# A change to a kernel

A Trainium2 kernel in Tile for eight cores. Each change is traced through the code before it is run; then its result is given, and at the end why.

## The inputs

From the reference program:

~~~python
D_MODEL = 1024
BATCH = 1
SEQ = 1024
DEPTH = 2
DEC_BATCH = 1
DEC_SEQ = 512
PAST_LEN = 128
N_META = 16
HEAD_DIM = 64
BLOCK = 128
WINDOW = 128
ROPE_THETA = 10000.0
EPS = 1e-6
NEG_INF = -1e30
A_WIDTH = D_MODEL // 2
A_HEADS = A_WIDTH // HEAD_DIM
A_KV_HEADS = A_HEADS // 4
A_GROUP = A_HEADS // A_KV_HEADS
B_WIDTH = D_MODEL - A_WIDTH
B_VDIM = 2 * HEAD_DIM
B_HEADS = B_WIDTH // B_VDIM
MIX_WIDTH = A_WIDTH + B_WIDTH
A_Q = A_HEADS * HEAD_DIM
A_KV = A_KV_HEADS * HEAD_DIM
B_QK = 2 * B_HEADS * HEAD_DIM
IN_SIZES = (A_Q, A_KV, A_KV, A_WIDTH, B_QK, B_QK, B_WIDTH, B_WIDTH)
IN_WIDTH = A_Q + 2 * A_KV + A_WIDTH + 2 * B_QK + 2 * B_WIDTH
kernel_name = 'hymba_style_window_gqa_diff_attn_encoder'
_drawn_inputs = setup_float32
def setup_float32(seed: int = 0) -> dict:
    key = jax.random.key(0)
    ks = jax.random.split(key, 14)
    f32 = jnp.float32
    return {
        'x_prompt': jax.random.normal(ks[0], (BATCH, SEQ, D_MODEL), f32),
        'x_sample': jax.random.normal(ks[1], (DEC_BATCH, DEC_SEQ, D_MODEL), f32),
        'meta_tokens': jax.random.normal(ks[2], (N_META, D_MODEL), f32),
        'w_in': jax.random.normal(ks[3], (DEPTH, D_MODEL, IN_WIDTH), f32) * D_MODEL ** -0.5,
        'w_out': jax.random.normal(ks[4], (DEPTH, MIX_WIDTH, D_MODEL), f32) * MIX_WIDTH ** -0.5,
        'pre_norm_g': 1.0 + 0.02 * jax.random.normal(ks[5], (DEPTH, D_MODEL), f32),
        'post_norm_g': 1.0 + 0.02 * jax.random.normal(ks[6], (DEPTH, D_MODEL), f32),
        'sink_logits': 0.5 * jax.random.normal(ks[7], (DEPTH, A_HEADS), f32),
        'lambda_q1': 0.1 * jax.random.normal(ks[8], (DEPTH, HEAD_DIM), f32),
        'lambda_k1': 0.1 * jax.random.normal(ks[9], (DEPTH, HEAD_DIM), f32),
        'lambda_q2': 0.1 * jax.random.normal(ks[10], (DEPTH, HEAD_DIM), f32),
        'lambda_k2': 0.1 * jax.random.normal(ks[11], (DEPTH, HEAD_DIM), f32),
        'subln_g': 1.0 + 0.02 * jax.random.normal(ks[12], (DEPTH, B_VDIM), f32),
    }
def setup_float32(seed=0):
    import zlib
    import numpy as np
    out = dict(_drawn_inputs(seed))
    spreads = {}
    factors = {}
    for name, (base, spread) in spreads.items():
        noise = np.random.default_rng([zlib.crc32(name.encode()), seed]).standard_normal(out[name].shape)
        drawn = base * np.exp(spread * noise) if base else spread * noise
        out[name] = __import__('jax').numpy.asarray(drawn.astype(out[name].dtype))
    for name, factor in factors.items():
        out[name] = (out[name] * factor).astype(out[name].dtype)
    return out
def setup_inputs():
    return {k: jnp.asarray(v).astype(jnp.bfloat16) for k, v in setup_float32(0).items()}
~~~

## The kernel

This version passes the check below. Parts that the changes do not touch are left out, as marked.

~~~python
import math
from contextlib import ExitStack
import numpy as np
import ml_dtypes
import concourse.bass as bass
from concourse import mybir
from concourse.libnrt import PhysicalAddress, get_dma_mask_from_physical, logical_to_physical_core_id
F32 = mybir.dt.float32
BF = mybir.dt.bfloat16
ALU = mybir.AluOpType
ACTF = mybir.ActivationFunctionType
AX = mybir.AxisListType
NC8 = ("core_a", "core_b", "hbm")
GROUPS = [list(range(8))]
EPS = 1e-6
T = 196
# ... lines 17 to 35 left out
def _consts():
    ident = np.eye(128, dtype=np.float32)
# ... lines 38 to 62 left out
def emit(tc, ins, outs, tabs, safe, flag):
    tab_d, cst_d, mm_d = tabs
    nc = tc.nc
    V, A, P, G = nc.vector, nc.scalar, nc.tensor, nc.gpsimd
    FS = {"P": 128, "S": 68}
# ... lines 68 to 74 left out
    with tc.sbuf_pool(name="const", bufs=1) as cp, \
# ... lines 76 to 79 left out
        def big(name):
            return pp.tile([128, 2, 512], F32, name=name, tag="big", bufs=2)
        def acc(name, dt=F32):
            return pp.tile([128, 512 if dt == F32 else 1024], dt, name=name, tag="acc", bufs=3)
        def misc(name, dt=F32):
            return pp.tile([128, 512 if dt == F32 else 1024], dt, name=name, tag="misc", bufs=1)
        A.preload_act_table_set(LOADSETS)
        with tc.manual_schedule():
            ends = {}
            def open_gather():
                ends["P"] = wp.tile([128, 8, 1024], BF, name="ea", tag="w_aq")
                ends["S"] = wp.tile([64, 8, 1024], BF, name="eb", tag="w_ag") if safe else wp.tile([128, 4, 1024], BF, name="eb", tag="w_bk")
                shared = [ends["P"][:], ends["S"][:]] + ([] if safe else [oka[:]])
                return stack.enter_context(tc.collective(replica_groups=GROUPS, shared_outs=shared, sems=4))
            def gather(cc, i, src, dst, whole, out):
                if safe:
                    inc = cc.remote_dma_broadcast_einops(whole, src, remote_sem=cc.sems[i], repeat="R p f -> S p R f")
                    cc.wait_inc(cc.sems[i], inc, acquire=[whole])
                    nc.sync.dma_start(out=out, in_=whole)
                    return
                for arm in tc.SwitchCoreId([mybir.EngineType.Pool, mybir.EngineType.SP], n=512):
                    rank = arm.logical % 8
                    first = arm.logical - rank
                    phys = [logical_to_physical_core_id(first + r, arm.node_id_4, trn_type="TRN2") for r in range(8)]
                    masks_ = [get_dma_mask_from_physical(p, phys[0]) for p in phys]
                    pa = PhysicalAddress.from_phys(phys[0], node_id=arm.node_id_4)
                    assert pa.rid == arm.pa.rid and phys[rank] == int(arm) % 128
                    cc.remote_dma(dst(rank), src, remote_sem=cc.sems[i], pid=pa.pnc, routing_id=arm.pa.rid, dma_engine_mask=masks_[rank])
                    if rank == 0:
                        cc.wait_inc(cc.sems[i], sum(bin(m).count("1") for m in masks_), acquire=[whole])
                        nc.sync.dma_start(out=out, in_=whole)
            def check(cc):
# ... lines 112 to 116 left out
                inc = cc.remote_dma_broadcast_einops(oka[:], okm[:], remote_sem=cc.sems[3], repeat="R p f -> S p R f")
                cc.wait_inc(cc.sems[3], inc, acquire=[oka[:]])
# ... lines 119 to 126 left out
            def open_collective(l):
                sndk, sndq, K, ra, rb = {}, {}, {}, {}, {}
                for s in "SP":
                    F = FS[s]
# ... lines 131 to 133 left out
                    ra[s] = dp.tile([F, 8, 64], BF, name=f"ra{s}{l}", tag=f"ra{s}", bufs=1)
                    rb[s] = dp.tile([F, 8, 128], BF, name=f"rb{s}{l}", tag=f"rb{s}", bufs=1)
                F = FS["S"]
# ... lines 137 to 143 left out
                cc = stack.enter_context(tc.collective(replica_groups=GROUPS, shared_outs=shared, sems=15 if l == 0 else 13))
# ... lines 145 to 165 left out
            ident, rot, ones = cst[:, 0:128], cst[:, 128:256], cst[:, 256:384]
# ... lines 167 to 169 left out
            W = {}
# ... lines 171 to 203 left out
            pgb = cp.tile([128, 1024], BF, name="pgb")
            nc.gpsimd.dma_start(out=pgb[:], in_=ins["post_norm_g"][1].partition_broadcast(128))
            epst = cp.tile([128, 2], F32, name="epst")
# ... lines 207 to 235 left out
            PAs = {s: ap.tile([128, FS[s] // 16 if s == "P" else 4, 3, 128], BF, name=f"PA{s}") for s in "PS"}
# ... lines 237 to 242 left out
            for s, x, n in (("S", xb, 68), ("P", xa, 128)):
                F = FS[s]
                newT(xT, "xT", s, 0), newT(hT, "hT", s, 0), newT(sq, "sq", s, 0, 1)
                pt = acc(f"ptx{s}", BF)
                ptv = pt[:, 0:8 * F].rearrange("p (c t) -> p c t", t=F)
# ... lines 248 to 253 left out
            def rsqrt(out, in_, n, nparts=128, tmp=None):
                t = out if tmp is None else tmp
                A.activation(t, in_, ACTF.Ln, bias=epst[0:nparts, 0:1], scale=1.0 / n)
                A.activation(out, t, ACTF.Exp, scale=-0.5)
            sublns = cp.tile([128, 2], F32, name="sublns")
# ... lines 259 to 261 left out
            def small_vectors():
# ... lines 263 to 273 left out
            for l in range(2):
                if l == 0:
                    rstd, cs, rtk, ys = {}, {}, {}, {}
                def prenorm(s, l=l):
                    F = FS[s]
# ... lines 279 to 292 left out
                def proj(out, w, n, s):
                    F = FS[s]
# ... lines 295 to 299 left out
                def rope(src, n, outf, s, name):
                    F = FS[s]
                    raw = dp.tile([128, 4, F], BF, name=name + "raw", tag="raw" + s)
                    A.activation(raw[:, 0:n, :], src, ACTF.Copy)
                    def fin():
                        t1 = dp.tile([128, 4, F], BF, name=name + "t1", tag="t1" + s)
                        t2 = dp.tile([128, 4, F], BF, name=name + "t2", tag="t2" + s)
                        pr = acc(f"{name}rot")
                        prv = pr[:, 0:n * F].rearrange("p (b t) -> p b t", t=F)
                        P.matmul(prv, rot, raw[:, 0:n, :], start=True, stop=True)
                        V.tensor_tensor(t1[:, 0:n, :], raw[:, 0:n, :], cs[s][:, 0, :].unsqueeze(1).to_broadcast([128, n, F]), ALU.mult)
                        V.tensor_tensor(t2[:, 0:n, :], prv, cs[s][:, 1, :].unsqueeze(1).to_broadcast([128, n, F]), ALU.mult)
                        return outf(t1, t2)
                    return fin
                (sndk, sndq, K, ra, rb, sbv, sav, rbv, rav, rvP), cc = opened.pop() if opened else open_collective(l)
                if True:
                    nsem = [0]
                    def a2a(dst, src, pat="R p S f -> S p R f"):
                        sem = cc.sems[nsem[0]]
                        nsem[0] += 1
                        inc = cc.remote_dma_broadcast_einops(dst, src, remote_sem=sem, rearrange=pat)
                        cc.wait_inc(sem, inc, acquire=[dst])
                        return cc.last_trigger
                    done = {}
                    def stage_kv(s):
                        t = proj(big(f"pkv{s}{l}")[:, 0, :], W["kv", l], 2 if s == "S" else 1, s)
                        F = FS[s]
                        def out_ak(t1, t2):
                            akc = dp.tile([128, F], BF, name=f"akc{s}{l}", tag=f"akc{s}", bufs=1)
                            V.tensor_tensor(akc[:], t1[:, 0, :], t2[:, 0, :], ALU.add)
                            V.tensor_copy(sndk[s][0:64, 0:4, :], akc[0:64, :].unsqueeze(1).to_broadcast([64, 4, F]))
                            V.tensor_copy(sndk[s][0:64, 4:8, :], akc[64:128, :].unsqueeze(1).to_broadcast([64, 4, F]))
                            if s == "S":
                                avc = dp.tile([128, F], BF, name=f"avc{l}", tag="avc", bufs=1)
                                V.tensor_tensor(avc[:], t[:, 1, :], rstd[s], ALU.mult)
                                V.tensor_copy(sav[:, 0:4, :], avc[0:64, :].unsqueeze(1).to_broadcast([64, 4, F]))
                                V.tensor_copy(sav[:, 4:8, :], avc[64:128, :].unsqueeze(1).to_broadcast([64, 4, F]))
                                a2a(rav[:], sav[:])
                        return rope(t[:, 0:1, :], 1, out_ak, s, f"ak{s}{l}")
                    def stage_bk(s):
                        t = proj(big(f"pbk{s}{l}")[:, 0, :], W["bk", l], 4, s)
                        def out_bk(t1, t2):
                            V.tensor_tensor(sndk[s][64:128, 0::2, :], t1[0:64], t2[0:64], ALU.add)
                            done["k", s] = V.tensor_tensor(sndk[s][64:128, 1::2, :], t1[64:128], t2[64:128], ALU.add)
                            a2a(K[s][:], sndk[s][:])
                        return rope(t, 4, out_bk, s, f"bk{s}{l}")
                    def stage_q(s, h):
                        nm = "aq" if h == 0 else "bq"
                        t = proj(big(f"pq{h}{s}{l}")[:, 0, :], W[nm, l], 4, s)
                        def out_q(t1, t2):
                            for e in range(2):
                                r = slice(64 * e, 64 * e + 64)
                                done["q" + str(h), s] = V.tensor_tensor(sndq[s][64 * h:64 * h + 64, e::2, :], t1[r], t2[r], ALU.add)
                            r = slice(64 * h, 64 * h + 64)
                            a2a(Q["AB"[h], s][r], sndq[s][r])
                        return rope(t, 4, out_q, s, f"q{h}{s}{l}")
                    def stage_v(s):
                        t = big(f"pv{s}{l}")
                        F = FS[s]
                        if s == "S":
                            tv = proj(t[:, 0, :], W["bv", l], 4, s)
# ... lines 361 to 365 left out
                        def fin():
                            if s == "S":
                                V.tensor_tensor(sbv[:, 0::2, :], tv, rstd[s].unsqueeze(1).to_broadcast([128, 4, F]), ALU.mult)
                                done["v", s] = V.tensor_copy(sbv[:, 1::2, :], sbv[:, 0::2, :])
                                a2a(rbv[:], sbv[:])
                                return
                            sv = sndv[:].rearrange("p (a b) f -> p a b f", b=4)
                            avt = t[:, 1, 0:128].rearrange("p (a d) -> p a d", d=64).unsqueeze(2).to_broadcast([128, 2, 4, 64])
                            A.activation(sv[:, :, :, 129:193], avt, ACTF.Copy, scale=rtk[s])
                            bvt = t[:, 0, :].rearrange("p (a d) -> p a d", d=128)
                            A.activation(sndv[:, 0::2, 0:128], bvt, ACTF.Copy, scale=rtk[s])
                            done["v", s] = V.tensor_copy(sndv[:, 1::2, 0:128], sndv[:, 0::2, 0:128])
                            a2a(rvP[:], sndv[:])
                        return fin
                    gate = {}
                    def stage_gate(s, h):
                        F = FS[s]
                        if h == 0:
                            gate[s] = dp.tile([128, 8, F], BF, name=f"gate{s}{l}", tag=f"gate{s}", bufs=1)
                        t = proj(big(f"pg{h}{s}{l}")[:, 0, :], W["ag" if h == 0 else "bg", l], 4, s)
                        F = FS[s]
                        def fin():
                            z = dp.tile([128, 4, F], BF, name=f"z{s}{l}{h}", tag="z" + s)
                            e = dp.tile([128, 4, F], F32, name=f"e{s}{l}{h}", tag="e" + s, bufs=1)
# ... lines 390 to 400 stand in the diff
                    rvx = ap.tile([128, 640], BF, name=f"rvx{l}", tag="rvx")
                    rax = ap.tile([64, 640], BF, name=f"rax{l}", tag="rax")
                    def unpack(dst, src, n):
                        V.tensor_copy(dst[:, 0:512].rearrange("p (r t) -> p r t", t=64), src[0:n, :, 0:64])
                        V.tensor_copy(dst[:, 512:640].rearrange("p (r t) -> p r t", t=16), src[0:n, :, 52:68])
                    def operands_S():
                        unpack(rax, rav, 64)
                        unpack(rvx, rbv, 128)
                        for j0, n in ((0, 4), (4, 1)):
                            pt = acc(f"pvt{l}{j0}", BF)
                            ptv = pt[:].rearrange("p (c t) -> p c t", t=256)
                            for i in range(n):
                                c = slice(128 * (j0 + i), 128 * (j0 + i) + 128)
                                P.transpose(ptv[:, i, 0:128], rvx[:, c], ident)
                                P.transpose(ptv[:, i, 128:192], rax[:, c], ident[0:64, 0:64])
                            if j0 == 0:
                                A.activation(VBs[:, 0:4, 0:128], ptv[:, :, 0:128], ACTF.Copy)
                                V.tensor_copy(VAs[:, 0:4, 0:64], ptv[:, :, 128:192])
                            else:
                                for i in range(2):
                                    V.tensor_scalar(VBs[:, 4 + i, 0:128], ptv[:, 0, 0:128], vm[:, i:i + 1], None, ALU.mult)
                                    V.tensor_scalar(VAs[:, 4 + i, 0:64], ptv[:, 0, 128:192], vm[:, i:i + 1], None, ALU.mult)
# ... lines 423 to 439 left out
                    def put(s, half, dst0, dst1, src, rl, n):
                        d = src.shape[-1]
                        rlb = rl.unsqueeze(2).to_broadcast([128, n, d])
                        t = so[half, s]
                        if s == "P":
                            m = V.tensor_tensor(t[:, dst0:dst1, :], src, rlb, ALU.mult)
                        else:
                            V.tensor_tensor(t[:, 2 * dst0:2 * dst1:2, :], src[0:64], rlb[0:64], ALU.mult)
                            m = V.tensor_tensor(t[:, 2 * dst0 + 1:2 * dst1:2, :], src[64:128], rlb[64:128], ALU.mult)
                        done["o" + half, s] = m
                    def send_o(s, half):
                        dst = (ra if half == "A" else rb)[s]
                        return a2a(dst[0:128 if s == "P" else 64], so[half, s][:])
                    esq, MB = {}, {}
                    def masked(t, h, s, j):
                        nb = NB[s]
                        if h == "A" and j < nb:
# ... lines 457 to 459 left out
                            P.matmul(tw[:, 0::2, :], ident, masks, start=True, stop=False, skip_group_check=True)
# ... lines 461 to 466 left out
                    def meta_scores(out, h, s, b):
                        mk = mmask[:, int(s == "S"), :].unsqueeze(1).to_broadcast([128, 4, 128])
                        P.matmul(out, ident, mk, start=True, stop=False, skip_group_check=True)
                        P.matmul(out, ksrc(s, NB[s]), qsrc(h, s, b, b + 4), start=False, stop=True, skip_group_check=True)
                    def maxima(h, s):
                        nb = NB[s]
                        mx = dp.tile([128, 8, 128], BF, name=f"mx{h}{s}{l}", tag="yn", bufs=1)
                        V.memset(mx[:], -1e30)
                        for j in range(nb + 1):
                            v, b0, b1 = masked(big(f"smx{h}{s}{l}{j}"), h, s, j)
                            V.tensor_tensor(mx[:, b0:b1, :], mx[:, b0:b1, :], v, ALU.max)
                        pt = misc(f"pmx{h}{s}{l}", BF)
                        ptv = pt[:].rearrange("p (c t) -> p c t", t=128)
                        for b in range(nb):
                            P.transpose(ptv[:, b, :], mx[:, b, :], ident)
                        mq = dp.tile([128, 8], F32, name=f"mq{h}{s}{l}", tag="mq")
                        V.tensor_reduce(mq[:, 0:nb], ptv[:, 0:nb, :], AX.X, ALU.max)
# ... lines 484 to 487 left out
                        MB[h, s] = ap.tile([128, 8, 128], BF, name=f"MB{h}{s}{l}", tag="yP")
                        V.tensor_scalar(MB[h, s][:, 0:nb, :], mb[:, 0:nb].unsqueeze(2).to_broadcast([128, nb, 128]), -1.0, None, ALU.mult)
                        if h == "A":
                            esq[s] = dp.tile([128, 8], F32, name=f"esq{s}{l}", tag="esq")
                            A.activation(esq[s][:, 0:nb], mb[:, 0:nb], ACTF.Exp, scale=-SC, bias=sinkf[:, l:l + 1])
                    def submax(out, h, s, b):
                        if safe:
                            P.matmul(out, MB[h, s][:, b, :], ident, start=False, stop=True, skip_group_check=True)
# ... lines 496 to 498 left out
                        so["A", s] = dp.tile([128 if s == "P" else 64, 8, 64], BF, name=f"soA{s}{l}", tag=f"soA{s}", bufs=1)
# ... lines 500 to 553 left out
                    def steps_B(s):
# ... lines 555 to 559 left out
                        def scores(j):
# ... lines 561 to 570 left out
                            pb = dp.tile([128, 1024], BF, name=f"pb{l}{s}{j}", tag="pb", bufs=3)
# ... lines 572 to 589 left out
                    def pipeline(steps, extra={}):
                        for i in range(len(steps) + 2):
                            if i < len(steps):
                                steps[i][0]()
                            if i in extra:
                                extra[i]()
                            if i >= 2:
                                steps[i - 2][1]()
                    def step_metas():
                        groups = []
                        esm = es if not safe else dp.tile([16, 4], F32, name="esm", tag="esm")
                        def safe_scores():
# ... lines 602 to 605 left out
                            for p in range(2):
                                ms = misc(f"ms{p}")
                                col = gi = 0
                                for h, w in (("B", 129), ("A", 65)):
                                    for s in "PS":
# ... lines 611 to 613 left out
                                        for j in (range(NB[s] + 1) if h == "B" else (0, NB[s])):
                                            o = ms[:, col:col + 16]
                                            mk = mmask[:, int(s == "S"), 0:16] if j == NB[s] else masks[:, 0, 112:128] if h == "A" else None
                                            if mk is not None:
                                                P.matmul(o, ident, mk, start=True, stop=False, skip_group_check=True)
# ... lines 619 to 621 left out
                                            else:
                                                P.matmul(o, MBm[:, gi, :], ident[0:16, 0:16], start=False, stop=True, skip_group_check=True)
# ... lines 624 to 628 left out
                                if p == 0:
                                    pt = acc("pmxm", BF)
                                    ptv = pt[:].rearrange("p (c t) -> p c t", t=128)
                                    for gi in range(4):
                                        P.transpose(ptv[0:16, gi, :], mxm[:, gi, :], ident)
                                    mqm = dp.tile([16, 4], F32, name="mqm", tag="mqm")
                                    V.tensor_reduce(mqm[:], ptv[0:16, 0:4, :], AX.X, ALU.max)
                                    V.tensor_scalar(mqm[:, 2:4], mqm[:, 2:4], sink8[0:16, l:l + 1], None, ALU.max)
                                    V.tensor_copy(mbm[:], mqm[:])
                                    V.tensor_scalar(MBm[:], mbm[:].unsqueeze(2).to_broadcast([16, 4, 128]), -1.0, None, ALU.mult)
                                    A.activation(esm[:], mbm[:], ACTF.Exp, scale=-SC, bias=sinkf[0:16, l:l + 1])
                            A.activation(PQ[:, 0:288], ms[:, 0:288], ACTF.Exp, scale=SC)
                        def scores():
                            if safe:
                                return safe_scores()
                            ms = misc("ms")
# ... lines 645 to 655 left out
                            A.activation(PQ[:, 0:288], ms[:, 0:288], ACTF.Exp, scale=SC)
                            for c0 in (224, 256):
                                V.tensor_tensor(PQ[:, c0:c0 + 16], PQ[:, c0:c0 + 16], keep[:, 112:128], ALU.mult)
                        def outputs():
                            sma = ap.tile([16, 2, 64], BF, name="sma")
                            smb = ap.tile([16, 2, 128], BF, name="smb")
                            mo = misc("mo")
# ... lines 663 to 668 left out
                            for gi, (h, w, s, tl) in enumerate(groups):
                                rl = rls[0:16, 24 + gi:25 + gi]
                                si = int(s == "S")
                                if h == "B":
                                    V.reciprocal(rl, mo[0:16, off + 128:off + 129])
                                    V.tensor_scalar(smb[:, si, :], mo[0:16, off:off + 128], rl, None, ALU.mult)
                                else:
                                    V.tensor_scalar(rl, mo[0:16, off + 64:off + 65], esm[0:16, gi:gi + 1] if safe else es[0:16, l:l + 1], None, ALU.add)
                                    V.reciprocal(rl, rl)
                                    V.tensor_scalar(sma[:, si, :], mo[0:16, off:off + 64], rl, None, ALU.mult)
                                off += w
                            a2a(ra["S"][64:68], sma[:], "R (S p) a f -> S (a p) R f")
                            a2a(rb["S"][64:68], smb[:], "R (S p) a f -> S (a p) R f")
                        return [(scores, outputs)]
                    og = {}
                    ow = {}
                    def owner_diff(s):
                        n = FS[s] if (l == 0 or s == "P") else 64
                        b = rb[s]
                        dd = dp.tile([128, 4, 128], F32, name=f"dd{l}{s}", tag="dd", bufs=1)
                        V.scalar_tensor_tensor(dd[0:n], b[0:n, 1::2, :], nlam[0:n, l:l + 1], b[0:n, 0::2, :], ALU.mult, ALU.add)
# ... lines 690 to 700 stand in the diff
                        pt = misc(f"pt{s}{l}", BF)
                        ptv = pt[:].rearrange("p (c t) -> p c t", t=128)
                        a2 = ra[s][0:n].rearrange("p r d -> p (r d)")
                        for c in range(4):
                            P.transpose(ptv[:, c, 0:n], a2[:, 128 * c:128 * c + 128], ident[0:n, 0:n])
                        for c in range(4):
                            P.transpose(ptv[:, 4 + c, 0:n], ow[s][0:n, c, :], ident[0:n, 0:n])
                        def fin():
                            V.tensor_tensor(og[s][:, 0:4, 0:n], ptv[:, 0:4, 0:n], gate[s][:, 0:4, 0:n], ALU.mult)
                            V.scalar_tensor_tensor(og[s][:, 4:8, 0:n], ptv[:, 4:8, 0:n], sublns[:, l:l + 1], gate[s][:, 4:8, 0:n], ALU.mult, ALU.mult)
                        return fin
                    def out0(s, hook={}):
                        F = FS[s] if l == 0 else 64
                        wo = W["out", l]
                        sq2 = dp.tile([128, 8, F], BF, name=f"sqo{s}{l}", tag=f"sq{s}", bufs=1)
                        pog = dp.tile([128, 8, F], BF, name=f"pog{s}{l}", tag=f"pog{s}", bufs=1)
                        for c0 in range(0, 8, 2):
                            t = acc(f"po{s}{l}{c0}")
                            tv = t[:, 0:2 * F].rearrange("p (b t) -> p b t", t=F)
                            for c in range(c0, c0 + 2):
                                for k in range(8):
                                    P.matmul(tv[:, c - c0, :], wo[:, k, 128 * c:128 * c + 128], og[s][:, k, 0:F], start=(k == 0), stop=(k == 7))
                            if c0 in hook:
                                hook[c0]()
                            A.activation(sq2[:, c0:c0 + 2, :], tv, ACTF.Square)
                            for c in range(c0, c0 + 2):
                                A.activation(pog[:, c, :], tv[:, c - c0, :], ACTF.Copy, scale=post_g(l, c))
                        def fin1(l=l):
                            pso = misc(f"pso{s}{l}")
                            for c in range(8):
                                P.matmul(pso[:, 0:F], ones, sq2[:, c, :], start=(c == 0), stop=(c == 7))
                            rs2f = dp.tile([128, F], F32, name=f"rs2f{s}{l}", tag=f"rs2f{s}", bufs=1)
                            rs2 = dp.tile([128, F], BF, name=f"rs2{s}{l}", tag=f"rs2{s}", bufs=1)
                            rsqrt(rs2[:], pso[:, 0:F], 1024, tmp=rs2f[:])
                            return lambda: fin2(l, rs2)
                        def fin2(l, rs2):
                            xo, x1 = xT[s], newT(xT, "xT", s, l + 1)
                            if l == 0:
                                newT(hT, "hT", s, 1), newT(sq, "sq", s, 1, 1)
                            for h in range(2):
                                cs4 = slice(4 * h, 4 * h + 4)
                                V.tensor_tensor(pog[:, cs4, :], pog[:, cs4, :], rs2[:].unsqueeze(1).to_broadcast([128, 4, F]), ALU.mult)
                                V.tensor_tensor(x1[:, cs4, 0:F], pog[:, cs4, :], xo[:, cs4, 0:F], ALU.add)
                                if l == 0:
                                    A.activation(sq[s][:, cs4, :], x1[:, cs4, :], ACTF.Square)
                                    for c in range(4 * h, 4 * h + 4):
                                        V.tensor_scalar(hT[s][:, c, :], x1[:, c, :], pre_g(1, c), None, ALU.mult)
                        return fin1
                    x1s = {}
                    def to_tokens(dst, s):
                        n = 128 if s == "P" else 64
                        pt = acc("x1t" + s, BF)
# ... lines 753 to 780 stand in the diff
                            new = [it() if it else None]
                            pend = [f for f in [g() for g in pend] + new if callable(f)]
                    def k_(f, *a):
                        return lambda: f(*a)
                    def with_loads(f, args, key, *loads):
                        def go():
                            g = f(*args)
                            def h():
                                r = g()
                                for nm in loads:
                                    for d in (load_wout(l) if nm == "out" else load_w(l, nm)):
                                        after(d, done[key])
                                return r
                            return h
                        return go
                    attn = steps_A("S") + steps_B("S")
                    if l == 0:
                        prenorm("S"), prenorm("P")
                        def opS():
                            unpack(Kx, K["S"], 128)
                            operands_S()
                            A.activation(es[:], sinkt[:], ACTF.Exp)
                        run([k_(stage_kv, "S"), k_(stage_kv, "P"), k_(stage_bk, "S"), k_(stage_bk, "P"),
                             k_(stage_q, "S", 0), k_(stage_q, "P", 0), with_loads(stage_v, ("S",), ("v", "S"), "ag"), k_(stage_v, "P"),
                             k_(stage_q, "S", 1), with_loads(stage_q, ("P", 1), ("q1", "P"), "bg", "out"), opS])
                        def loads1():
                            for nm in ("kv", "bk", "aq"):
                                after(load_w(1, nm)[0], done["oB", "S"])
                        attn += steps_A("P") + step_metas() + steps_B("P")
                        pend = []
                        def gates_a():
                            pend.append(stage_gate("S", 0))
                            pend.append(stage_gate("P", 0))
# ... lines 814 to 820 stand in the diff
                        for nm in ("ag", "bg"):
                            load_w(1, nm)
                        f = f()
                        o = owner_T("S")
# ... lines 825 to 831 stand in the diff
                        fS()
                        fP = out0("P")
                    else:
                        prenorm("S")
                        run([k_(stage_kv, "S"), k_(stage_bk, "S"), fP, k_(stage_q, "S", 0), k_(stage_v, "S"), k_(stage_q, "S", 1)])
                        prenorm("P")
                        def q0P():
                            g = stage_q("P", 0)
                            def fin():
                                g()
                                unpack(Kx, K["S"], 128)
                            return fin
                        run([k_(stage_kv, "P"), k_(stage_bk, "P"), q0P, k_(stage_v, "P"),
                             k_(stage_q, "P", 1), operands_S])
                        def loads1():
                            for d in load_wout(1):
                                after(d, done["oB", "S"])
                        x1s["P"] = ap.tile([128, 1024], BF, name="x1P", tag="xa")
                        attn += steps_A("P") + steps_B("P")
                        pend = []
                        def gates_S():
                            pend.append(stage_gate("S", 0))
                            pend.append(stage_gate("S", 1))
# ... lines 855 to 884 stand in the diff
            stack.close()
~~~

## The check

Each version is built for the chip and then run in the instruction-level simulator with its race detector on. The run must end, and the outputs must be finite and agree with the reference within bounds. A version can fail by a data race, a semaphore race, a deadlock, NaN or inf, wrong values, a read of memory that it has not written, or a refusal by the build. The simulator fills memory that was never written with NaN and refuses most reads of bytes that still belong to an earlier tile. Tile gives a tile its slot at its first write; tiles of one tag take their slots in the order in which the code first writes them, while other ready work may be reordered; a deadlock over slots is found when the kernel is built.

## Change 1, to the kernel above

~~~diff
--- before.py
+++ after.py
@@ -390,11 +390,9 @@
                             V.tensor_tensor(z[:], t, rstd[s].unsqueeze(1).to_broadcast([128, 4, F]), ALU.mult)
                             V.tensor_scalar(e[:], z[:], -40.0, None, ALU.max)
                             A.activation(e[:], e[:], ACTF.Exp, scale=-1.0)
-                            A.activation(e[:], e[:], ACTF.Ln, bias=epst[:, 1:2])
-                            sg = dp.tile([128, 4, F], BF, name=f"sg{s}{l}{h}", tag="sg" + s)
-                            A.activation(sg[:], e[:], ACTF.Exp, scale=-1.0)
                             def fin2():
-                                V.tensor_tensor(gate[s][:, 4 * h:4 * h + 4, :], sg[:], z[:], ALU.mult)
+                                V.tensor_scalar(e[:], e[:], 1.0, None, ALU.add)
+                                V.tensor_tensor(gate[s][:, 4 * h:4 * h + 4, :], z[:], e[:], ALU.divide)
                             return fin2
                         return fin
                     Kx = ap.tile([128, 640], BF, name=f"Kx{l}", tag="Kx")
@@ -690,11 +688,29 @@
                         dsq = dp.tile([128, 4, 128], F32, name=f"dsq{l}{s}", tag="dsq", bufs=1)
                         A.activation(dsq[0:n], dd[0:n], ACTF.Square)
                         dss = dp.tile([128, 4], F32, name=f"dss{l}{s}", tag="dss")
-                        V.tensor_reduce(dss[0:n], dsq[0:n], AX.X, ALU.add)
-                        rsqrt(dss[0:n], dss[0:n], 128, n)
                         dn = dp.tile([128, 4, 128], BF, name=f"dn{l}{s}", tag="dn")
-                        V.tensor_tensor(dn[0:n], dd[0:n], dss[0:n].unsqueeze(2).to_broadcast([n, 4, 128]), ALU.mult)
                         ow[s] = dn
+                        def fin():
+                            V.tensor_reduce(dss[0:n], dsq[0:n], AX.X, ALU.add)
+                            rsqrt(dss[0:n], dss[0:n], 128, n)
+                            return lambda: V.tensor_tensor(dn[0:n], dd[0:n], dss[0:n].unsqueeze(2).to_broadcast([n, 4, 128]), ALU.mult)
+                        return fin
+                    def owner_TA(s):
+                        n = 128
+                        og[s] = dp.tile([128, 8, FS[s]], BF, name=f"og{s}{l}", tag=f"og{s}", bufs=1)
+                        pt = misc(f"pta{s}{l}", BF)
+                        ptv = pt[:].rearrange("p (c t) -> p c t", t=128)
+                        a2 = ra[s][0:n].rearrange("p r d -> p (r d)")
+                        for c in range(4):
+                            P.transpose(ptv[:, c, 0:n], a2[:, 128 * c:128 * c + 128], ident[0:n, 0:n])
+                        return lambda: V.tensor_tensor(og[s][:, 0:4, 0:n], ptv[:, 0:4, 0:n], gate[s][:, 0:4, 0:n], ALU.mult)
+                    def owner_TB(s):
+                        n = 128
+                        pt = misc(f"ptb{s}{l}", BF)
+                        ptv = pt[:].rearrange("p (c t) -> p c t", t=128)
+                        for c in range(4):
+                            P.transpose(ptv[:, c, 0:n], ow[s][0:n, c, :], ident[0:n, 0:n])
+                        return lambda: V.scalar_tensor_tensor(og[s][:, 4:8, 0:n], ptv[:, 0:4, 0:n], sublns[:, l:l + 1], gate[s][:, 4:8, 0:n], ALU.mult, ALU.mult)
                     def owner_T(s):
                         n = FS[s] if (l == 0 or s == "P") else 64
                         og[s] = dp.tile([128, 8, FS[s]], BF, name=f"og{s}{l}", tag=f"og{s}", bufs=1)
@@ -753,28 +769,28 @@
                         for c in range(8):
                             P.transpose(pt[0:n, 128 * c:128 * c + 128], xT[s][:, c, 0:n], ident)
                         A.activation(dst[:], pt[0:n, :], ACTF.Copy)
-                    def out1(s, hook={}):
-                        n = 128 if s == "P" else 64
+                    def out1(hook):
                         wo = W["out", 1]
-                        ys[s] = ap.tile([n, 1024], BF, name="y" + s)
-                        t = big(f"py{s}")
-                        for k in range(8):
-                            if k in hook:
-                                hook[k]()
+                        ys["P"] = ap.tile([128, 1024], BF, name="yP")
+                        t = [acc(f"py{h}") for h in range(2)]
+                        for k0 in (0, 4):
+                            if k0:
+                                hook()
                             for h in range(2):
-                                P.matmul(t[0:n, h, :], og[s][:, k, 0:n], wo[:, k, 512 * h:512 * h + 512], start=(k == 0), stop=(k == 7))
-                        def fin():
-                            norm_out(s, t, n)
-                        return fin
-                    def norm_out(s, t, n):
-                        jk = dp.tile([128, 1024], BF, name=f"jk{s}", tag="pb", bufs=3)
-                        yss = dp.tile([128, 1], F32, name=f"yss{s}", tag="yss")
-                        tv = t[0:n].rearrange("p a b -> p (a b)")
-                        A.activation(jk[0:n], tv, ACTF.Square, accum_out=yss[0:n])
-                        rsqrt(yss[0:n], yss[0:n], 1024, n)
-                        yn = dp.tile([128, 1024], BF, name=f"yn{s}", tag="yn", bufs=1)
-                        V.scalar_tensor_tensor(yn[0:n], tv, yss[0:n], pgb[0:n], ALU.mult, ALU.mult)
-                        V.tensor_tensor(ys[s][:], yn[0:n], x1s[s][:], ALU.add)
+                                for k in range(k0, k0 + 4):
+                                    P.matmul(t[h][:], og["P"][:, k, :], wo[:, k, 512 * h:512 * h + 512], start=(k == 0), stop=(k == 7))
+                        yss = dp.tile([128, 2], F32, name="yss", tag="yss")
+                        jk = dp.tile([128, 1024], BF, name="jkP", tag="pb", bufs=3)
+                        yn = dp.tile([128, 1024], BF, name="ynP", tag="yn", bufs=1)
+                        for h in range(2):
+                            A.activation(jk[:, 512 * h:512 * h + 512], t[h][:], ACTF.Square, accum_out=yss[:, h:h + 1])
+                        V.tensor_tensor(yss[:, 0:1], yss[:, 0:1], yss[:, 1:2], ALU.add)
+                        rsqrt(yss[:, 0:1], yss[:, 0:1], 1024)
+                        def half(h):
+                            c = slice(512 * h, 512 * h + 512)
+                            V.scalar_tensor_tensor(yn[:, c], t[h][:], yss[:, 0:1], pgb[:, c], ALU.mult, ALU.mult)
+                            V.tensor_tensor(ys["P"][:, c], yn[:, c], x1s["P"][:, c], ALU.add)
+                        return half
                     def run(items):
                         pend = []
                         for it in list(items) + [None] * 3:
@@ -814,7 +830,7 @@
                             flush()
                         def flush():
                             pend[:] = [f for f in [g() for g in pend] if callable(f)]
-                        pipeline(attn, {1: gates_a, 3: flush, 10: loads1, 14: small_vectors, 21: lambda: owner_diff("S")})
+                        pipeline(attn, {1: gates_a, 3: flush, 10: loads1, 14: small_vectors, 21: lambda: owner_diff("S")()()})
                         for nm in ("bv", "bq"):
                             after(load_w(1, nm)[0], done["oB", "P"])
                         f, h = stage_gate("S", 1), stage_gate("P", 1)
@@ -825,7 +841,7 @@
                         h = h()
                         f()
                         o()
-                        fS = out0("S", {4: lambda: (owner_diff("P"), h())})
+                        fS = out0("S", {4: lambda: (owner_diff("P")()(), h())})
                         oP = owner_T("P")
                         oP()
                         fS = fS()
@@ -855,30 +871,38 @@
                             flush()
                         def flush():
                             pend[:] = [f for f in [g() for g in pend] if callable(f)]
-                        pipeline(attn, {8: gates_S, 9: flush, 10: lambda: (flush(), loads1()), 12: lambda: to_tokens(x1s["P"], "P"), 19: lambda: owner_diff("S")})
+                        gp = {}
+                        def at(k, f):
+                            def go():
+                                gp[k] = f()
+                            return go
+                        pipeline(attn, {8: gates_S, 9: flush, 10: lambda: (flush(), loads1()), 12: lambda: to_tokens(x1s["P"], "P"),
+                                        13: at(0, k_(stage_gate, "P", 0)), 14: at(0, lambda: gp[0]()), 15: lambda: gp[0](),
+                                        19: at("d", lambda: owner_diff("S")()), 20: lambda: (gp["d"](), owner_TA("P")()), 21: at("T", k_(owner_T, "S"))})
                         stack.close()
                         cc = open_gather()
-                        f, h = stage_gate("P", 0), stage_gate("P", 1)
-                        o = owner_T("S")
-                        o()
-                        f, h = f(), h()
-                        fS = out0("S", {4: lambda: (owner_diff("P"), f(), h())})
-                        oP = owner_T("P")
-                        oP()
+                        g1 = stage_gate("P", 1)
+                        gp["T"]()
+                        d = owner_diff("P")
+                        g1 = g1()
+                        d = d()
+                        fS = out0("S", {4: lambda: (d(), g1())})
+                        owner_TB("P")()
                         fS = fS()
                         fS()
                         ys["S"] = ap.tile([64, 1024], BF, name="yS", tag="xb")
-                        py = out1("P", {5: lambda: to_tokens(ys["S"], "S")})
+                        half = out1(lambda: to_tokens(ys["S"], "S"))
                         if not safe:
                             check(cc)
-                        eb = ends["S"]
+                        eb, ea = ends["S"], ends["P"]
                         if safe:
                             gather(cc, 1, ys["S"][:], None, eb[:], outs[1][0].rearrange("(r p) d -> p r d", p=64))
                         else:
                             gather(cc, 1, ys["S"][:], lambda r: eb[64 * (r % 2):64 * (r % 2) + 64, r // 2, :], eb[:], outs[1][0].rearrange("(a q) d -> q a d", q=128))
-                        py()
-                        ea = ends["P"]
-                        gather(cc, 0, ys["P"][:], lambda r: ea[:, r, :], ea[:], outs[0][0].rearrange("(r p) d -> p r d", p=128))
+                        for i in range(2):
+                            half(i)
+                            c = slice(512 * i, 512 * i + 512)
+                            gather(cc, 2 * i, ys["P"][:, c], lambda r: ea[:, r, c], ea[:, :, c], outs[0][0].rearrange("(r p) d -> p r d", p=128)[:, :, c])
                         if not safe:
                             count()
                 stack.close()
~~~

### Trace

**1. The hunks in order.**
- `stage_gate`: the `Ln`/`Exp` pair and tile `sg` go. `fin2` adds 1.0 to `e` and divides `z` by `e`. Tags `e{s}` (`bufs=1`), `z{s}` and `gate{s}`.
- `owner_diff` now returns `fin`, which returns the multiply into `dn`. Tags `dd` and `dsq` (both `bufs=1`), `dss`, `dn`.
- New `owner_TA` and `owner_TB` split `owner_T` for P. One `misc` bank each; `og`, `ra`, `ow`, `gate`.
- `out1`: one `big` becomes two `acc` tiles. `norm_out` is folded in and returns `half`. Tags `yss`, `pb`, `yn`, `yP`.
- Layer 0: the two `owner_diff` calls become `()()`.
- Layer 1: P's first gate moves into the pipeline at 13 to 15, and `owner_TA("P")` and the transposes of `owner_T("S")` at 20 and 21; `owner_diff("S")`, at 19 before, is now staged over 19 and 20. The tail is reordered, and P's gather is split by column halves on sems 0 and 2.

**2. Gate values.** The old form is z·exp(−ln(1+exp(−z))), given that the bias column holds 1. The new form is z/(1+exp(−max(z,−40))). The clamp bounds the exponential at about 2.4e17, far inside fp32, and the divisor is at least 1, so neither inf nor a zero divisor arises. `z` (bf16) and `e` (fp32) are both in SBUF, from partition 0, on VectorE. The Trainium skill names the divide ALU operation in describing reciprocal. Storing a quotient instead of a product with a rounded `sg` loses nothing.

**3. Lifetime of `e`.** Formerly its last reader was the final `Exp` inside `fin`; now it is the divide in `fin2`.
- Layer 0 pairs S with P, on tags `eS` and `eP`, so each tag holds one at a time. The second pair comes after the flush at 3.
- Layer 1, `gates_S`: `pend.append(stage_gate("S", 0))`, `pend.append(stage_gate("S", 1))`, then `flush()`. The flush runs `fin` S0, then `fin` S1; the flush at 9 runs both `fin2`.

Does `V.tensor_scalar(e[:], z[:], -40.0, None, ALU.max)` of S1 wait for ever? `eS` has one slot. S1's first write needs S0's `e` released, and that release needs S0's divide, which the code writes later on the same engine. If VectorE took strict code order, this would be a cycle.

**4. The cycle tested.** The stated rule orders first writes within one tag and lets other ready work be reordered. S0's `fin2` needs S0's `e` after its `Exp`, S0's `z`, and the `gateS` slot. Its operations are not first writes of `eS`. The layer-0 `gateS` readers are `owner_T("S")` operations written before layer 1, and nothing of S1 feeds S0's divide. `z` has no `bufs=1`, and both S gates already held `z` through `fin2` before the change. S0's add and divide can therefore go ahead of S1's first write, which frees the slot. Under that rule there is no closed cycle. The effect of `tc.manual_schedule()` on this freedom is not shown, so a risk remains.

**5. P gates in layer 1.** P0: matmuls at 13, `fin` at 14, `fin2` at 15. P1 starts after the pipeline, so the two `eP` lifetimes do not overlap in the code. `gate["P"]` is created when `h == 0`, at 13, and its first half is written at 15, before the read at 20. P1's half is written in out0's hook at 4, ahead of `owner_TB("P")`.

**6. `owner_diff` staging.** At 19 `owner_diff("S")()` runs `dd`, the square, the reduce and rsqrt; `gp["d"]` holds the multiply. At 20 that writes `dn`. At 21 `owner_T("S")` transposes `ow["S"]`, which is that `dn`. P's `dd` comes after the pipeline, so `dd` with one slot is free by then. P's multiply runs in the hook through `d()`, before `owner_TB` reads `ow["P"]`. Layer 0's `()()` runs all three stages in place, as before.

**7. Is `ra["P"]` received before 20?** `loads1` at 10 reads `done["oB", "S"]`, a dictionary entry made while building. Extras run before `steps[i - 2][1]()`, so outputs only up to step 7 exist by then, and S has at most 8 steps. By the extra at 20, outputs through step 17 are written, leaving room for ten `steps_A("P")` steps. The exact count and the line that calls `send_o` are left out; nothing printed puts the receive later.

**8. Do extras 20 and 21 run?** Layer 0 uses 21 with one extra step from `step_metas`, so layer 1 reaches at least 20. Extra 21 needs one more step than that bound gives. The step builders are left out; no fault is shown.

**9. The `misc` bank, one slot.** `owner_TA("P")()` transposes and evacuates at once at 20. `owner_T("S")` takes the bank at 21 and `gp["T"]()` frees it after `open_gather`. `owner_TB("P")()` evacuates at once, before `fS()` takes `pso`. Each holder's reader precedes the next holder in the code.

**10. `owner_TA`/`owner_TB` indices.** TA fills `og[:, 0:4]` from four transposes of `ra`. TB fills `og[:, 4:8]` from `ptv[:, 0:4]`, matching its own transposes into c 0 to 3, where `owner_T` used 4 to 7. FS["P"] is 128, so all columns are written. Each operation has one PSUM tensor, which meets VectorE's limit of one PSUM tensor input.

**11. `out1` banks.** `py0` and `py1` take two of three `acc` slots; the hook's `x1tS` takes the third. The `po` tiles of out0 were evacuated earlier. Per bank, k runs 0 to 3, then 4 to 7, with start at 0 and stop at 7. The hook's transposes clear written-bits in their own bank only: the Trainium skill's PSUM page limits the zero region to the output's 2 KiB bank. So `py` partial sums survive the break. `og[:, 0:4]` dates from 20 and `og[:, 4:8]` from `owner_TB`.

**12. Normalisation.** Each half's `accum_out` writes its own `yss` column; the add sums them before `rsqrt(yss[:, 0:1], ..., 1024)`, whose default `nparts` of 128 fits. Every column of `yn` and `ys["P"]` is written by half 0 or half 1, with `x1s["P"]` written at 12. VectorE following ScalarE on `py` banks gets Tile's dependencies.

**13. Split gather.** Sem 0 carries columns 0 to 511, sem 2 carries 512 to 1023, sem 1 carries S, and `check` uses sem 3. `sems=4` covers all. Each wait is on its own semaphore with the full mask sum, so one half's increments cannot satisfy the other's wait. The `c` captured by the lambda is used inside the call, before it is rebound. `ea[:, r, c]` and the output slices are disjoint between halves, and each output DMA follows its wait with `acquire=[whole]`. In safe mode `whole` is [128, 8, 512], matching the pattern with a [128, 512] source.

**14. Space.** `sg` disappears and `yss` grows by 4 bytes. The PSUM tags are unchanged. The growth is negligible.

**15. Weighing.** The riskiest new access is S1's first write of `e` in layer 1, with S0's `e` still to be read. The line that frees it is S0's `ALU.divide`, which is ready independently and may be moved ahead. A deadlock found at build is the leading alternative if the manual schedule keeps VectorE in strict code order. The remaining accesses have writers ahead of their readers, or rest on lines left out. The forecast is a pass, with that reservation.

Verdict before the run: it passes the check (chance of passing: 56 in 100).

### Result

The version deadlocked.

~~~text
concourse.bass_interp.DeadlockException: Deadlock detected!
Tile eS11_2111 (needed by I-2113, InstTensorScalarPtr from kernel.py::391) is waiting for a slot of tag 'eS' of pool 'dbl' (bufs=1); all of that tag's slots are held by eS10_2106.
Tile sa1P6_2156 (needed by I-2157, InstMatmult from kernel.py::519) is waiting for a slot of tag 'big' of pool 'ps' (bufs=2); all of that tag's slots are held by sa1P2_2119, sa1P4_2141.
If the tiles on a line above must be live at the same time, raise bufs= for their tag or give some of them another tag.
Core 0, ins I-2114, InstActivation from kernel.py::392 deadlocked waiting for instruction I-2113, InstTensorScalarPtr from kernel.py::391 to complete in instruction I-2114
Core 0, ins I-2124, InstActivation from kernel.py::523 deadlocked waiting for instruction I-2114, InstActivation from kernel.py::392 to start in instruction I-2124
Core 0, ins I-2125, InstTensorScalarPtr from kernel.py::394 deadlocked waiting for instruction I-2113, InstTensorScalarPtr from kernel.py::391 to start in instruction I-2125
Core 0, ins I-2126, InstTensorTensor from kernel.py::395 deadlocked waiting for instruction I-2125, InstTensorScalarPtr from kernel.py::394 to complete in instruction I-2126
Core 0, ins I-2127, InstTensorScalarPtr from kernel.py::394 deadlocked waiting for instruction I-2114, InstActivation from kernel.py::392 to complete in instruction I-2127
Core 0, ins I-2127, InstTensorScalarPtr from kernel.py::394 deadlocked waiting for instruction I-2126, InstTensorTensor from kernel.py::395 to start in instruction I-2127
Core 0, ins I-2128, InstTensorTensor from kernel.py::395 deadlocked waiting for instruction I-2127, InstTensorScalarPtr from kernel.py::394 to complete in instruction I-2128
Core 0, ins I-2132, InstReciprocal from kernel.py::583 deadlocked waiting for instruction I-2128, InstTensorTensor from kernel.py::395 to start in instruction I-2132
[cut]
~~~

## Trying a fix

Step 3 found it: `eS11_2111`, needed by I-2113, waits for `eS10_2106`; I-2125 waits for I-2113, so the freeing divide I-2126 stays behind. The `sa1P6_2156` line likely follows. Two slots for S suffice; P's `e` lifetimes never overlap. The message is cut.

~~~diff
--- before.py
+++ after.py
@@ -387,5 +387,5 @@
                         def fin():
                             z = dp.tile([128, 4, F], BF, name=f"z{s}{l}{h}", tag="z" + s)
-                            e = dp.tile([128, 4, F], F32, name=f"e{s}{l}{h}", tag="e" + s, bufs=1)
+                            e = dp.tile([128, 4, F], F32, name=f"e{s}{l}{h}", tag="e" + s, bufs=2 if s == "S" else 1)
                             V.tensor_tensor(z[:], t, rstd[s].unsqueeze(1).to_broadcast([128, 4, F]), ALU.mult)
                             V.tensor_scalar(e[:], z[:], -40.0, None, ALU.max)
~~~

S1's first write takes the second `eS` slot, so both `fin` calls proceed and `fin2` later divides each tile. The extra slot is 4 × 68 × 4 = 1088 bytes per partition; removed `sgS` freed 544 bytes per slot, likely in two slots, so space stays level. Remaining risks are a `big` slot held by P's gate from 13 to 14 and left-out receives behind `owner_TA`. A pass is more likely than not. Chance of passing: 85 in 100.

The patched version stopped with an error in the simulator.

~~~text
concourse.bass_interp.WorkerFailure: Worker process crashed during simulation: 1 (exit code 1), 2 (exit code 1), 3 (exit code 1), 4 (exit code 1), 5 (exit code 1), 6 (exit code 1), 7 (exit code 1), 8 (exit code 1)
Worker 1 raised NotImplementedError: DVE TensorTensor wait:S[DVE_88]>=68 out=[dt.bfloat16@gateS0_708_set:[[544, 128], [1, 272]]] in=[dt.bfloat16@zS00_776_set:[[272, 128], [1, 272]], dt.float32@eS00_777_set:[[272, 128], [1, 272]]] op=AluOpType.divide  update:S[DVE_88]++1 layer=timed_kernel: divide has no VectorE implementation on trn2 (neuron-cc rejects it); use GpSimd
(The other workers' errors are in this exception's `raised`, and on stderr.)
~~~

### A second try, on top of the first

The second `eS` slot removed the reported deadlock, which had hidden another fault: the simulator now reaches layer 0. Worker 1's message names a `TensorTensor` with output `gateS0_708`, inputs `zS00_776` and `eS00_777` and `op=AluOpType.divide`, and says that divide has no VectorE implementation on trn2. That is the line of `fin2` that change 1 wrote as `V.tensor_tensor(..., z[:], e[:], ALU.divide)`; step 2 wrongly took it as available. The other workers' errors are not printed. A repair can form `z` over `1 + exp(-z)` with operations that VectorE has. `V.reciprocal(rl, rl)` already runs in place on fp32, so `V.reciprocal` on `e` and then `ALU.mult` keep the removal of `Ln` and `sg`. No other printed line uses `ALU.divide`.

~~~diff
--- before.py
+++ after.py
@@ -393,5 +393,6 @@
                             def fin2():
                                 V.tensor_scalar(e[:], e[:], 1.0, None, ALU.add)
-                                V.tensor_tensor(gate[s][:, 4 * h:4 * h + 4, :], z[:], e[:], ALU.divide)
+                                V.reciprocal(e[:], e[:])
+                                V.tensor_tensor(gate[s][:, 4 * h:4 * h + 4, :], z[:], e[:], ALU.mult)
                             return fin2
                         return fin
~~~

The rejected operation is replaced by `V.reciprocal` and `ALU.mult`, both in use elsewhere on VectorE. The divisor lies between 1 and about 2.4e17, so its reciprocal stays a normal fp32 number, and the product is rounded once to bf16. No tile is added. The layer-1 reordering and the split gather have still not run in the simulator, so a hidden race there is the main remaining risk; a pass is likelier. Chance of passing: 84 in 100.

The patched version passed the check.

The run confirms the two repairs together; the patched version was not run on a chip. It cures both faults and gives up no overlap of the change: `Ln` and `sg` stay out. It spends a second `eS` slot, and `V.reciprocal` with `ALU.mult` stands in for one divide. That `sgS` had two slots was a guess at the left-out pool line. The reordering and the split gather passed with the rest.

## Why change 1 failed

S0's add and divide did not overtake as step 4 allowed; that `tc.manual_schedule()` keeps them in place is inferred. The message holds S0's add behind S1's `ALU.max`, the first write of S1's `e`, an order no data between the two S tiles asks for. When the last reader of a one-slot tile is held behind the next first write of its tag, the two wait for each other; here a second slot broke that cycle. Before the change the last reader of `e` was the final `Exp` in `fin`, and one `flush()` runs S0's `fin` ahead of S1's.

The second fault is independent: a divide is not an operation that VectorE has on trn2, by the simulator's message, which adds that neuron-cc rejects it. The sigmoid was formed with ScalarE's `Exp` and `Ln` before the change, so no divide was asked for.

On a chip. The build stops while the instructions are being ordered, so no program exists and nothing reaches a chip.

The trace in hindsight. Step 4 went wrong. Step 3 had the cycle and said that strict order would close it; step 4 dismissed it with "S0's add and divide can therefore go ahead of S1's first write". It assumed reordering although `with tc.manual_schedule():` encloses all this code, and noted that only as a risk. Step 15 named the access as the riskiest, but its "ready independently and may be moved ahead" repeats the error.

Step 2 went wrong as well. It checked the range of the divisor rightly, then accepted the divide because an ALU operation of that name is described with reciprocal. A datapath step that serves reciprocal does not show that `tensor_tensor` may divide. The kernel's own softmax lines, `V.reciprocal` followed by `ALU.mult`, pointed to the safe form.

Step 3 places the flushes rightly, and its remark on layer 0 stands, since S and P use different tags there. Steps 7 and 8 rested on left-out step counts; the patched version keeps the same extras and passed.

To carry over. When a change moves the last read of a one-slot tile into a later stage, list every place that queues two instances of that tag together; under a manual schedule, if the first's last read is held behind the second's first write, move that read ahead of it in the written order or give the tag another slot. A read that waits for nothing behind that write may be written later. When a change also brings in a new operation, establish that its engine has it in that instruction before weighing its values.
